# Feed-forward hidden tile moved from the permanent pool into staged pools, with a four-part split of the hidden dimension and deeper weight staging

A Trainium2 kernel in Tile, reviewed for correctness before it was run.

## The reference

~~~python
import jax, jax.numpy as jnp
from jax import lax
import numpy as np
D_MODEL = 2048
BATCH = 1
SEQ = 256
DEPTH = 2
CHUNK = 64
EPS = 1e-6
N_EVEN = (DEPTH + 1) // 2
N_ODD = DEPTH // 2
GMLP_BLOCK = 128
A_HEADS = 8
A_HEAD_DIM = D_MODEL // 2 // A_HEADS
D_A = A_HEADS * A_HEAD_DIM
POOL_WINDOWS = (2, 4, 8, 16)
B_GROUPS = len(POOL_WINDOWS)
B_GROUP_DIM = D_MODEL // 2 // B_GROUPS
D_B = B_GROUPS * B_GROUP_DIM
C_HEADS = 16
Q_LORA = 512
KV_LORA = 512
NOPE_DIM = 128
ROPE_DIM = 64
V_DIM = 128
ROPE_THETA = 10000.0
Q_BLOCK = 128
D_FF = -(-8 * D_MODEL // (3 * 256)) * 256
kernel_name = "hybrid_gmlp_pool_mla_stream_trunk"
def rmsnorm(x, g):
    xf = x.astype(jnp.float32)
    y = xf * lax.rsqrt(jnp.mean(xf * xf, axis=-1, keepdims=True) + EPS)
    return (y * g.astype(jnp.float32)).astype(x.dtype)
def apply_rope(x, cos, sin):
    xf = x.astype(jnp.float32)
    half = x.shape[-1] // 2
    x1, x2 = xf[..., :half], xf[..., half:]
    return jnp.concatenate([x1 * cos - x2 * sin, x2 * cos + x1 * sin], axis=-1).astype(x.dtype)
def gmlp_mixer(uv, g_v, w_s, b_s):
    B_, S_, _ = uv.shape
    uv = jax.nn.gelu(uv)
    u, v = uv[..., :D_A], uv[..., D_A:]
    v = rmsnorm(v, g_v)
    nb = S_ // GMLP_BLOCK
    v = v.reshape(B_, nb, GMLP_BLOCK, A_HEADS, A_HEAD_DIM)
    pos_chunk = jnp.arange(GMLP_BLOCK) // CHUNK
    mask = (pos_chunk[None, :] <= pos_chunk[:, None]).astype(w_s.dtype)
    w = w_s * mask[None]
    mix = jnp.einsum('hts,bnshd->bnthd', w, v) + jnp.swapaxes(b_s, 0, 1)[None, None, :, :, None]
    return u * mix.reshape(B_, S_, D_A)
def multi_scale_pool(z, w_pool, scale):
    B_, S_, _ = z.shape
    zg = z.reshape(B_, S_, B_GROUPS, B_GROUP_DIM)
    cs = jnp.cumsum(zg.astype(jnp.float32), axis=1)
    cs = jnp.pad(cs, ((0, 0), (1, 0), (0, 0), (0, 0)))
    t1 = jnp.arange(1, S_ + 1)
    outs = []
    for g, win in enumerate(POOL_WINDOWS):
        c = cs[:, :, g]
        lo = jnp.pad(c, ((0, 0), (win - 1, 0), (0, 0)))[:, :S_]
        cnt = jnp.minimum(t1, win).astype(jnp.float32)[None, :, None]
        outs.append((c[:, 1:] - lo) / cnt)
    pooled = jnp.stack(outs, axis=2)
    d = (pooled - zg.astype(jnp.float32)).astype(z.dtype)
    y = jnp.einsum('bsgc,gcd->bsgd', d, w_pool).reshape(B_, S_, D_B)
    return y * scale
def mla(h, w_in_c, g_cq, g_ckv, w_uq, w_ukv, w_out_c, cos, sin):
    B_, S_, _ = h.shape
    p = h @ w_in_c
    c_q = p[..., :Q_LORA]
    c_kv = p[..., Q_LORA:Q_LORA + KV_LORA]
    k_rope = apply_rope(p[..., Q_LORA + KV_LORA:], cos, sin)
    q = (rmsnorm(c_q, g_cq) @ w_uq).reshape(B_, S_, C_HEADS, NOPE_DIM + ROPE_DIM)
    q_nope = q[..., :NOPE_DIM]
    q_rope = apply_rope(q[..., NOPE_DIM:], cos[:, None, :], sin[:, None, :])
    kv = (rmsnorm(c_kv, g_ckv) @ w_ukv).reshape(B_, S_, C_HEADS, NOPE_DIM + V_DIM)
    k_nope, v = kv[..., :NOPE_DIM], kv[..., NOPE_DIM:]
    nq = S_ // Q_BLOCK
    key_chunk = jnp.arange(S_) // CHUNK
    sm_scale = (NOPE_DIM + ROPE_DIM) ** -0.5
    def to_blocks(t):
        return jnp.moveaxis(t.reshape(B_, nq, Q_BLOCK, *t.shape[2:]), 1, 0)
    def attend(args):
        qn, qr, blk = args
        s = (jnp.einsum('bqhd,bkhd->bhqk', qn, k_nope)
             + jnp.einsum('bqhr,bkr->bhqk', qr, k_rope)).astype(jnp.float32) * sm_scale
        q_chunk = (blk * Q_BLOCK + jnp.arange(Q_BLOCK)) // CHUNK
        mask = key_chunk[None, :] <= q_chunk[:, None]
        s = jnp.where(mask[None, None], s, -jnp.inf)
        pr = jax.nn.softmax(s, axis=-1).astype(v.dtype)
        return jnp.einsum('bhqk,bkhd->bqhd', pr, v)
    o = lax.map(attend, (to_blocks(q_nope), to_blocks(q_rope), jnp.arange(nq)))
    o = jnp.moveaxis(o, 0, 1).reshape(B_, S_, C_HEADS * V_DIM)
    return o @ w_out_c
def swiglu(h, w_gate, w_up, w_down):
    return (jax.nn.silu(h @ w_gate) * (h @ w_up)) @ w_down
def setup_inputs(seed: int = 0) -> dict:
    key = jax.random.key(seed)
    ks = jax.random.split(key, 24)
    f32 = jnp.float32
    def w(k, shape, fan_in):
        return jax.random.normal(k, shape, f32) * (fan_in ** -0.5)
    def gain(k, shape):
        return 1.0 + 0.05 * jax.random.normal(k, shape, f32)
    return {
        'x': jax.random.normal(ks[0], (BATCH, SEQ, D_MODEL), f32),
        'g_mix': gain(ks[1], (DEPTH, D_MODEL)),
        'g_ffn': gain(ks[2], (DEPTH, D_MODEL)),
        'g_final': gain(ks[3], (D_MODEL,)),
        'w_in_ab': w(ks[4], (N_EVEN, D_MODEL, 2 * D_A + D_B), D_MODEL),
        'g_v': gain(ks[5], (N_EVEN, D_A)),
        'w_s': w(ks[6], (N_EVEN, A_HEADS, GMLP_BLOCK, GMLP_BLOCK), GMLP_BLOCK),
        'b_s': 1.0 + 0.1 * jax.random.normal(ks[7], (N_EVEN, A_HEADS, GMLP_BLOCK), f32),
        'w_pool': w(ks[8], (N_EVEN, B_GROUPS, B_GROUP_DIM, B_GROUP_DIM), B_GROUP_DIM),
        'pool_scale': 1.0 + 0.1 * jax.random.normal(ks[9], (N_EVEN, D_B), f32),
        'w_out_ab': w(ks[10], (N_EVEN, D_A + D_B, D_MODEL), D_A + D_B),
        'w_in_c': w(ks[11], (N_ODD, D_MODEL, Q_LORA + KV_LORA + ROPE_DIM), D_MODEL),
        'g_cq': gain(ks[12], (N_ODD, Q_LORA)),
        'g_ckv': gain(ks[13], (N_ODD, KV_LORA)),
        'w_uq': w(ks[14], (N_ODD, Q_LORA, C_HEADS * (NOPE_DIM + ROPE_DIM)), Q_LORA),
        'w_ukv': w(ks[15], (N_ODD, KV_LORA, C_HEADS * (NOPE_DIM + V_DIM)), KV_LORA),
        'w_out_c': w(ks[16], (N_ODD, C_HEADS * V_DIM, D_MODEL), C_HEADS * V_DIM),
        'w_gate': w(ks[17], (DEPTH, D_MODEL, D_FF), D_MODEL),
        'w_up': w(ks[18], (DEPTH, D_MODEL, D_FF), D_MODEL),
        'w_down': w(ks[19], (DEPTH, D_FF, D_MODEL), D_FF),
    }
def reference(x, g_mix, g_ffn, g_final, w_in_ab, g_v, w_s, b_s, w_pool, pool_scale, w_out_ab,
              w_in_c, g_cq, g_ckv, w_uq, w_ukv, w_out_c, w_gate, w_up, w_down):
    S_ = x.shape[1]
    pos = jnp.arange(S_, dtype=jnp.float32)
    inv_freq = ROPE_THETA ** (-jnp.arange(0, ROPE_DIM, 2, dtype=jnp.float32) / ROPE_DIM)
    ang = pos[:, None] * inv_freq[None, :]
    cos, sin = jnp.cos(ang), jnp.sin(ang)
    for layer in range(DEPTH):
        i = layer // 2
        h = rmsnorm(x, g_mix[layer])
        if layer % 2 == 0:
            p = h @ w_in_ab[i]
            a = gmlp_mixer(p[..., :2 * D_A], g_v[i], w_s[i], b_s[i])
            b = multi_scale_pool(p[..., 2 * D_A:], w_pool[i], pool_scale[i])
            mix = jnp.concatenate([a, b], axis=-1) @ w_out_ab[i]
        else:
            mix = mla(h, w_in_c[i], g_cq[i], g_ckv[i], w_uq[i], w_ukv[i], w_out_c[i], cos, sin)
        x = x + mix
        x = x + swiglu(rmsnorm(x, g_ffn[layer]), w_gate[layer], w_up[layer], w_down[layer])
    return rmsnorm(x, g_final)
_drawn_inputs = setup_inputs
def setup_inputs(seed=0):
    import zlib
    import numpy as np
    out = dict(_drawn_inputs(seed))
    spreads = {}
    factors = {'g_v': 3.106, 'g_cq': 8.0, 'g_ckv': 6.845}
    for name, (base, spread) in spreads.items():
        noise = np.random.default_rng([zlib.crc32(name.encode()), seed]).standard_normal(out[name].shape)
        drawn = base * np.exp(spread * noise) if base else spread * noise
        out[name] = __import__('jax').numpy.asarray(drawn.astype(out[name].dtype))
    for name, factor in factors.items():
        out[name] = (out[name] * factor).astype(out[name].dtype)
    return out
~~~

## The kernel before

This version passed the check below.

~~~python
from contextlib import ExitStack
import concourse.bass as bass
import concourse.tile as tile
from concourse import mybir
from concourse._compat import with_exitstack
from concourse.masks import make_identity
F32 = mybir.dt.float32
F32R = mybir.dt.float32r
AF = mybir.ActivationFunctionType
ALU = mybir.AluOpType
AX = mybir.AxisListType
P = 128
D = 2048
T = 256
KD = D // P
DFF = 5632
NF = DFF // P
PARTS = (4, 4, 3)
SEVEN = (2, 4, 6, 7)
EIGHT = tuple(j for j in range(KD // 2) if j not in SEVEN)
AHEAD = 2
EPS = 1e-6
NH = 16
SM = (128 + 64) ** -0.5
WIN = (2, 4, 8, 16)
SPLIT = 1024
@with_exitstack
def trunk(ctx: ExitStack, tc: tile.TileContext, a: dict, out: bass.AP):
    nc = tc.nc
    pool = lambda name, bufs, **kw: ctx.enter_context(tc.tile_pool(name=name, bufs=bufs, **kw))
    const = pool("const", 1)
    big = pool("big", 1)
    raws = pool("raws", 3)
    whs = pool("whs", 6)
    wls = pool("wls", 6)
    evs = pool("evs", 7)
    stat = pool("stat", 2)
    ps_mm = pool("ps_mm", 4, space=bass.MemoryType.PSUM)
    ps_sm = pool("ps_sm", 4, space=bass.MemoryType.PSUM)
    def stage(**bufs):
        st = ExitStack()
        return st, *(st.enter_context(tc.tile_pool(name=n, bufs=b)) for n, b in bufs.items())
    def ev(shape, dtype=F32):
        return evs.tile([P, *shape], dtype, name="ev")
    x = big.tile([P, 2, D], F32, name="x")
    xs = big.tile([P, KD, 2 * T], F32R, name="xs")
    pending = []
    gains = const.tile([P, a["gains"].shape[1]], F32, name="gains")
    nc.scalar.dma_start(out=gains, in_=a["gains"])
    cnt = const.tile([P, 16], F32, name="cnt")
    g_at = {}
    at = 0
    for name, n in GAINS:
        g_at[name] = at
        at += n
    def gain(name, i):
        return gains[:, g_at[name] + i:g_at[name] + i + 1]
    ones = const.tile([P, P], F32, name="ones")
    nc.vector.memset(ones, 1.0)
    ident = const.tile([P, P], F32, name="ident")
    make_identity(nc, ident)
    mhalf = const.tile([P, 2], F32, name="mhalf")
    nc.vector.memset(mhalf, -0.5)
    half = const.tile([P, 2], F32, name="half")
    nc.vector.memset(half, 0.5)
    warm = const.tile([P, 1], F32, name="warm")
    nc.scalar.activation(out=warm, in_=ones[:, 0:1], func=AF.Gelu_apprx_tanh)
    ps = ps_sm.tile([P, 512], F32, name="sm")
    for _ in range(10):
        nc.tensor.matmul(ps[:, :P], lhsT=ones, rhs=ones, start=True, stop=True)
    def split_weights(src, n):
        raw = raws.tile([P, 2 * SPLIT], F32, name="raw")
        nc.sync.dma_start(out=raw[:, :n], in_=src)
        return split_raw(raw, n)
    def split_raw(raw, n, step=SPLIT):
        parts = []
        for o in range(0, n, step):
            m = min(step, n - o)
            wh = whs.tile([P, SPLIT], F32R, name="wh")
            wl = wls.tile([P, SPLIT], F32R, name="wl")
            nc.scalar.activation(out=wh[:, :m], in_=raw[:, o:o + m], func=AF.Copy)
            nc.vector.tensor_tensor(out=wl[:, :m], in0=raw[:, o:o + m], in1=wh[:, :m].bitcast(F32), op=ALU.subtract)
            parts.append((wh, wl, m))
        return parts
    def column(w, nk, moving):
        ps = ps_mm.tile([P, 2 * T], F32, name="mm")
        k = 0
        for o in range(0, nk * P, 2 * SPLIT):
            n = min(2 * SPLIT, nk * P - o)
            for wh, wl, m in split_weights(w[:, o:o + n], n):
                for j in range(m // P):
                    product(ps, wh[:, j * P:(j + 1) * P], wl[:, j * P:(j + 1) * P], moving[:, k, :], k == 0, k == nk - 1)
                    k += 1
                    if k % 4 == 0:
                        next_pending()
        return ps
    def next_pending(n=1):
        for _ in range(min(n, len(pending))):
            pending.pop(0)()
    def product(ps, wh, wl, mv, first, last):
        if last and not first:
            nc.tensor.matmul(ps[:, :T], lhsT=wl, rhs=mv[:, :T], start=False, stop=False)
            nc.tensor.matmul(ps, lhsT=wh, rhs=mv, start=False, stop=True)
        else:
            nc.tensor.matmul(ps, lhsT=wh, rhs=mv, start=first, stop=False)
            nc.tensor.matmul(ps[:, :T], lhsT=wl, rhs=mv[:, :T], start=False, stop=last)
    def short_product(ps, wh, wl, mv, first, last):
        nc.tensor.matmul(ps[:, :T], lhsT=wh, rhs=mv[:, :T], start=first, stop=False)
        nc.tensor.matmul(ps[:, :T], lhsT=wh, rhs=mv[:, T:], start=False, stop=False)
        nc.tensor.matmul(ps[:, :T], lhsT=wl, rhs=mv[:, :T], start=False, stop=last)
    def columns(w, nk, nm, moving):
        per = (2 * SPLIT) // (nk * P)
        for m0 in range(0, nm, per):
            n = min(per, nm - m0)
            parts = split_weights(w[:, m0 * nk * P:(m0 + n) * nk * P], n * nk * P)
            for i in range(n):
                ps = ps_mm.tile([P, 2 * T], F32, name="mm")
                for k in range(nk):
                    o = (i * nk + k) * P
                    wh, wl, _ = parts[o // SPLIT]
                    s = slice(o % SPLIT, o % SPLIT + P)
                    short_product(ps, wh[:, s], wl[:, s], moving[:, k, :], k == 0, k == nk - 1)
                yield m0 + i, ps[:, :T]
    def gather_halves(ps):
        c = ev([T])
        nc.scalar.activation(out=c, in_=ps[:, T:], func=AF.Copy)
        s = ev([T])
        nc.vector.tensor_tensor(out=s, in0=ps[:, :T], in1=c, op=ALU.add)
        return s
    def split_into(dst, src, scale=None):
        if scale is None:
            nc.scalar.activation(out=dst[:, :T], in_=src, func=AF.Copy)
            nc.vector.tensor_tensor(out=dst[:, T:], in0=src, in1=dst[:, :T].bitcast(F32), op=ALU.subtract)
        else:
            nc.scalar.activation(out=dst[:, :T], in_=src, func=AF.Copy, scale=scale)
            nc.vector.scalar_tensor_tensor(out=dst[:, T:], in0=src, scalar=scale, in1=dst[:, :T].bitcast(F32),
                                           op0=ALU.mult, op1=ALU.subtract)
    def add_square(acc, src, first):
        if first:
            nc.scalar.activation(out=acc, in_=src, func=AF.Square)
        else:
            sq = ev([T])
            nc.scalar.activation(out=sq, in_=src, func=AF.Square)
            nc.vector.tensor_tensor(out=acc, in0=acc, in1=sq, op=ALU.add)
    def rstd_of(accs, n):
        ps = ps_sm.tile([P, 512], F32, name="sm")
        for t in range(2):
            for i, acc in enumerate(accs):
                nc.tensor.matmul(ps[:, t:t + 1], lhsT=acc[:, t * P:(t + 1) * P], rhs=ones[:, 0:1], start=i == 0, stop=i == len(accs) - 1)
        v = stat.tile([P, 2], F32, name="rstd_v")
        nc.vector.tensor_scalar(out=v, in0=ps[:, :2], scalar1=1.0 / n, scalar2=EPS, op0=ALU.mult, op1=ALU.add)
        tok = stat.tile([P, 2], F32, name="rtok")
        nc.gpsimd.tensor_tensor(out=tok, in0=v, in1=mhalf, op=ALU.pow)
        return tok
    def spread(tok):
        ps = ps_sm.tile([P, 512], F32, name="sm")
        for t in range(2):
            nc.tensor.matmul(ps[:, t * P:(t + 1) * P], lhsT=tok[:, t:t + 1].broadcast_to([P, P]), rhs=ident, start=True, stop=True)
        return ps[:, :T]
    def kept(ps, scale=1.0):
        r = qpool.tile([P, T], F32, name="rstd")
        nc.scalar.activation(out=r, in_=ps, func=AF.Copy, scale=scale)
        return r
    def token_product(ps, hi, lo, wh, wl, first, last):
        nc.tensor.matmul(ps, lhsT=hi, rhs=wh, start=first, stop=False)
        nc.tensor.matmul(ps, lhsT=hi, rhs=wl, start=False, stop=False)
        nc.tensor.matmul(ps, lhsT=lo, rhs=wh, start=False, stop=last)
    def block(parts, i):
        wh, wl, _ = parts[i // 2]
        s = slice(i % 2 * 512, i % 2 * 512 + 512)
        return wh[:, s], wl[:, s]
    def token_halves(nk, moving, evict, chunks):
        held = []
        for t in range(2):
            ps = ps_mm.tile([P, 512], F32, name="mm")
            for k in range(nk):
                if t == 0 and k % 4 == 0:
                    held.append(next(chunks))
                hi = moving[:, k, t * P:(t + 1) * P]
                lo = moving[:, k, T + t * P:T + (t + 1) * P]
                token_product(ps, hi, lo, *block(held[k // 4], k % 4), k == 0, k == nk - 1)
            evict(t, ps)
    def token_major(w, k0, nk, blocks, moving, evict, chunks=None):
        for c in blocks:
            pss = [ps_mm.tile([P, 512], F32, name="mm") for _ in range(2)]
            for i in range(0, nk, 4):
                if chunks is None:
                    parts = split_weights(w[c, :, (k0 + i) * 512:(k0 + i + 4) * 512], 2048)
                else:
                    parts = next(chunks)
                for k in range(i, i + 4):
                    wh, wl = block(parts, k - i)
                    for t in range(2):
                        hi = moving[:, k, t * P:(t + 1) * P]
                        lo = moving[:, k, T + t * P:T + (t + 1) * P]
                        token_product(pss[t], hi, lo, wh, wl, k == 0, k == nk - 1)
                next_pending(2)
            evict(c, pss)
    def turned(src, put):
        pt = ps_sm.tile([P, 512], F32, name="sm")
        for j in range(2):
            for t in range(2):
                o = j * T + t * P
                nc.tensor.transpose(pt[:, o:o + P], src(t, j), ident)
        put(pt)
    def into_trunk(w, k0, nk, moving, g, sums, chunks=None, scaled=None):
        def turn(m, src):
            def put(pt):
                for j in range(2):
                    split_into(xs[:, m + j, :], pt[:, j * T:(j + 1) * T], gain(g, m + j))
            def put_pair(pt):
                xg = ev([2, T])
                for j in range(2):
                    nc.scalar.activation(out=xg[:, j, :], in_=pt[:, j * T:(j + 1) * T], func=AF.Copy, scale=gain(g, m + j))
                seven = m // 2 in SEVEN
                if seven:
                    a11, a21, a12, a22 = xg[:, 0, :P], xg[:, 0, P:], xg[:, 1, :P], xg[:, 1, P:]
                    f = ev([3, P])
                    s1, s2, s4 = (f[:, i, :] for i in range(3))
                    nc.vector.tensor_tensor(out=s1, in0=a21, in1=a22, op=ALU.add)
                    nc.vector.tensor_tensor(out=s2, in0=s1, in1=a11, op=ALU.subtract)
                    nc.vector.tensor_tensor(out=a21, in0=a11, in1=a21, op=ALU.subtract)
                    nc.vector.tensor_tensor(out=s4, in0=a12, in1=s2, op=ALU.subtract)
                nc.scalar.activation(out=xs[:, m:m + 2, :T], in_=xg, func=AF.Copy)
                nc.vector.tensor_tensor(out=xs[:, m:m + 2, T:], in0=xg, in1=xs[:, m:m + 2, :T].bitcast(F32), op=ALU.subtract)
                if not seven:
                    return
                q = scaled["forms"][:, SEVEN.index(m // 2), :, :, :]
                nc.scalar.activation(out=q[:, 0, :, :], in_=f, func=AF.Copy)
                nc.vector.tensor_tensor(out=q[:, 1, :, :], in0=f, in1=q[:, 0, :, :].bitcast(F32), op=ALU.subtract)
            turned(src, put_pair if scaled else put)
        def turn_scaled(c):
            xn = []
            def two(m):
                for t in range(2 if m == 0 else 0):
                    e = ev([512])
                    nc.scalar.activation(out=e, in_=x[:, t, c * 512:(c + 1) * 512], func=AF.Copy, scale=scaled["by"][:, t:t + 1])
                    xn.append(e)
                turn(4 * c + m, lambda t, j: xn[t][:, (m + j) * P:(m + j + 1) * P])
            pending.extend([lambda: two(0), lambda: two(2)])
        def evict(c, pss):
            s = slice(c * 512, (c + 1) * 512)
            for t in range(2):
                nc.vector.tensor_tensor(out=x[:, t, s], in0=pss[t], in1=x[:, t, s], op=ALU.add)
            if g is None:
                return
            for t in range(2):
                sq = ev([512])
                nc.scalar.activation(out=sq, in_=x[:, t, s], func=AF.Square, accum_out=sums[:, t, c:c + 1])
            if g == "final":
                for t in range(2):
                    nc.vector.tensor_tensor(out=x[:, t, s], in0=x[:, t, s], in1=gfin[:, s], op=ALU.mult)
            elif scaled is None:
                for m in (4 * c, 4 * c + 2):
                    pending.append(lambda m=m: turn(m, lambda t, j: x[:, t, (m + j) * P:(m + j + 1) * P]))
            elif c == 2:
                scaled["by"], scaled["back"] = trunk_rstd(sums[:, :, :3], 1536, back=True)
                for b in range(3):
                    turn_scaled(b)
            elif c == 3:
                turn_scaled(3)
        if g != "final":
            token_major(w, k0, nk, range(4), moving, evict, chunks)
            return
        def finish(t, ps):
            s = slice(1536, 2048)
            y = x[:, t, s]
            nc.vector.tensor_tensor(out=y, in0=ps, in1=y, op=ALU.add)
            sq = ev([512])
            nc.scalar.activation(out=sq, in_=y, func=AF.Square, accum_out=sums[:, t, 3:4])
            v = stat.tile([P, 1], F32, name="rstd_s")
            nc.vector.tensor_reduce(out=v, in_=sums[:, t, :], axis=AX.X, op=ALU.add)
            nc.vector.tensor_scalar(out=v, in0=v, scalar1=1.0 / D, scalar2=EPS, op0=ALU.mult, op1=ALU.add)
            r = stat.tile([P, 1], F32, name="rtok")
            nc.gpsimd.tensor_tensor(out=r, in0=v, in1=mhalf[:, 0:1], op=ALU.pow)
            for c in (0, 2, 1, 3):
                z = x[:, t, c * 512:(c + 1) * 512]
                if c < 2:
                    nc.scalar.activation(out=z, in_=z, func=AF.Copy, scale=r)
                elif c == 2:
                    nc.vector.tensor_scalar(out=z, in0=z, scalar1=r, scalar2=None, op0=ALU.mult)
                else:
                    nc.vector.scalar_tensor_tensor(out=z, in0=z, scalar=r, in1=gfin[:, s], op0=ALU.mult, op1=ALU.mult)
                nc.sync.dma_start(out=out[:, t, c * 512:(c + 1) * 512], in_=z)
        token_major(w, k0, nk, range(3), moving, evict, chunks)
        token_halves(nk, moving, finish, chunks)
    def trunk_rstd(sums, n=D, back=False):
        v = stat.tile([P, 2], F32, name="rstd_s")
        nc.vector.tensor_reduce(out=v, in_=sums, axis=AX.X, op=ALU.add)
        nc.vector.tensor_scalar(out=v, in0=v, scalar1=1.0 / n, scalar2=EPS, op0=ALU.mult, op1=ALU.add)
        tok = stat.tile([P, 2], F32, name="rtok")
        nc.gpsimd.tensor_tensor(out=tok, in0=v, in1=mhalf, op=ALU.pow)
        if not back:
            return tok
        inv = stat.tile([P, 2], F32, name="rback")
        nc.gpsimd.tensor_tensor(out=inv, in0=v, in1=half, op=ALU.pow)
        return tok, inv
    def hidden():
        return big.tile([P, KD, 2 * T], F32R, name="hid")
    def forms():
        return big.tile([P, len(SEVEN), 2, 3, P], F32R, name="ckv")
    gfin = None
    def token_sums():
        return stat.tile([P, 2, 4], F32, name="tsum")
    vg = big.tile([P, 2, 1024], F32, name="ckv")
    vss = stat.tile([P, 2, 2], F32, name="vss")
    sums = big.tile([P, 8 + KD, T], F32, name="hid")
    acc, sq, xin = sums[:, :4, :], sums[:, 4:8, :], sums[:, 8:, :]
    pss = [[ps_mm.tile([P, 512], F32, name="mm") for t in range(2)] for c in range(2)]
    for k0 in range(0, KD, 2):
        raw = raws.tile([P, 2 * SPLIT], F32, name="raw")
        if k0 == 0:
            for k in range(2):
                nc.sync.dma_start(out=xin[:, k, :], in_=a["x"][:, k, :])
                for c in range(2 * k, 2 * k + 2):
                    nc.sync.dma_start(out=raw[:, c * 512:(c + 1) * 512], in_=a["w_v0"][0][:, c * 512:(c + 1) * 512])
        else:
            nc.sync.dma_start(out=xin[:, k0:k0 + 2, :], in_=a["x"][:, k0:k0 + 2, :])
            nc.sync.dma_start(out=raw, in_=a["w_v0"][k0 // 2])
        step = SPLIT if k0 else 512
        for k in (k0, k0 + 1):
            split_into(xs[:, k, :], xin[:, k, :], gain("mix0", k))
            parts = split_raw(raw[:, (k - k0) * 1024:(k - k0 + 1) * 1024], 1024, step)
            for c in range(2):
                wh, wl, _ = parts[c * 512 // step]
                s = slice(c * 512 % step, c * 512 % step + 512)
                for t in range(2):
                    hi = xs[:, k, t * P:(t + 1) * P]
                    lo = xs[:, k, T + t * P:T + (t + 1) * P]
                    nc.tensor.matmul(pss[c][t], lhsT=hi, rhs=wh[:, s], start=k == 0, stop=False)
                    nc.tensor.matmul(pss[c][t], lhsT=hi, rhs=wl[:, s], start=False, stop=False)
                    nc.tensor.matmul(pss[c][t], lhsT=lo, rhs=wh[:, s], start=False, stop=k == KD - 1)
        if k0 % 4 == 2:
            xk = xin[:, k0 - 2:k0 + 2, :]
            if k0 == 2:
                nc.scalar.activation(out=acc, in_=xk, func=AF.Square)
            else:
                nc.scalar.activation(out=sq, in_=xk, func=AF.Square)
                nc.vector.tensor_tensor(out=acc, in0=acc, in1=sq, op=ALU.add)
    nc.vector.tensor_tensor(out=acc[:, :2, :], in0=acc[:, :2, :], in1=acc[:, 2:, :], op=ALU.add)
    nc.vector.tensor_tensor(out=acc[:, 0, :], in0=acc[:, 0, :], in1=acc[:, 1, :], op=ALU.add)
    rtok = rstd_of([acc[:, 0, :]], D)
    rx = None
    for c in range(2):
        for t in range(2):
            s = slice(c * 512, (c + 1) * 512)
            nc.scalar.activation(out=vg[:, t, s], in_=pss[c][t], func=AF.Gelu_apprx_tanh, scale=rtok[:, t:t + 1])
            sq = ev([512])
            gone = nc.scalar.activation(out=sq, in_=vg[:, t, s], func=AF.Square, accum_out=vss[:, t, c:c + 1])
    with tc.issue_after(gone.ins):
        nc.scalar.dma_start(out=cnt, in_=a["cnt"])
        nc.scalar.dma_start(out=x, in_=a["xt"])
    vv = stat.tile([P, 2], F32, name="vv")
    nc.vector.tensor_tensor(out=vv, in0=vss[:, :, 0], in1=vss[:, :, 1], op=ALU.add)
    nc.vector.tensor_scalar(out=vv, in0=vv, scalar1=1.0 / 1024, scalar2=EPS, op0=ALU.mult, op1=ALU.add)
    vr = stat.tile([P, 2], F32, name="vr")
    nc.gpsimd.tensor_tensor(out=vr, in0=vv, in1=mhalf, op=ALU.pow)
    for t in range(2):
        nc.vector.tensor_scalar(out=vg[:, t, :], in0=vg[:, t, :], scalar1=vr[:, t:t + 1], scalar2=None, op0=ALU.mult)
    PAD = 16
    st, att, qpool = stage(att=1, qpool=2)
    pa = att.tile([P, 2, PAD + T], F32, name="pa")
    pb = att.tile([P, 2, PAD + T], F32, name="pb")
    nc.vector.memset(pa[:, :, :PAD], 0.0)
    nc.vector.memset(pb[:, :, :PAD], 0.0)
    ab = hidden()
    diff = big.tile([P, 4, 2 * T], F32R, name="sums")
    def pool_group(g, z):
        cur, step = z, 1
        for nxt in (pa, pb, pa, pb)[:g + 1]:
            nc.vector.tensor_tensor(out=nxt[:, :, PAD:], in0=cur[:, :, PAD:], in1=cur[:, :, PAD - step:PAD + T - step], op=ALU.add)
            cur, step = nxt, 2 * step
        win = WIN[g]
        d = att.tile([P, 2, T], F32, name="dd")
        nc.vector.scalar_tensor_tensor(out=d, in0=cur[:, :, PAD:], scalar=1.0 / win, in1=z[:, :, PAD:], op0=ALU.mult, op1=ALU.subtract)
        h = stat.tile([P, 2, 16], F32, name="head")
        for i in range(2):
            nc.vector.tensor_tensor(out=h[:, i, :win], in0=cur[:, i, PAD:PAD + win], in1=cnt[:, :win], op=ALU.mult)
            nc.vector.tensor_tensor(out=d[:, i, :win], in0=h[:, i, :win], in1=z[:, i, PAD:PAD + win], op=ALU.subtract)
            split_into(diff[:, 2 * (g % 2) + i, :], d[:, i, :])
    def pool_product(g):
        parts = split_weights(a["w_pool"][:, g * 512:(g + 1) * 512], 512)
        wh, wl, _ = parts[0]
        for i in range(2):
            ps = ps_mm.tile([P, 2 * T], F32, name="mm")
            for k in range(2):
                s = slice((i * 2 + k) * P, (i * 2 + k + 1) * P)
                short_product(ps, wh[:, s], wl[:, s], diff[:, 2 * (g % 2) + k, :], k == 0, k == 1)
            m = 2 * g + i
            split_into(ab[:, 8 + m, :], ps[:, :T], gain("pool", m))
    for g in range(4):
        z = qpool.tile([P, 2, PAD + T], F32, name="qn")
        nc.vector.memset(z[:, :, :PAD], 0.0)
        for i in range(2):
            ps = column(a["w_z0"][2 * g + i], KD, xs)
            if rx is None:
                rx = kept(spread(rtok))
            s = gather_halves(ps)
            nc.vector.tensor_tensor(out=z[:, i, PAD:], in0=s, in1=rx, op=ALU.mult)
        pool_group(g, z)
        if g:
            pool_product(g - 1)
    for m in range(8):
        wb = ev([2, P])
        nc.scalar.dma_start(out=wb, in_=a["w_s"][m])
        nc.gpsimd.memset(wb[64:128, 0, 0:64], 0.0)
        ps = column(a["w_u0"][m], KD, xs)
        if m == 1:
            pool_product(3)
        s = gather_halves(ps)
        nc.vector.tensor_tensor(out=s, in0=s, in1=rx, op=ALU.mult)
        u = ev([T])
        nc.scalar.activation(out=u, in_=s, func=AF.Gelu_apprx_tanh)
        mix = ps_sm.tile([P, 512], F32, name="sm")
        for t in range(2):
            nc.tensor.matmul(mix[:, t * P:(t + 1) * P], lhsT=vg[:, t, m * P:(m + 1) * P], rhs=wb[:, 0, :], start=True, stop=True)
        y = ev([T])
        for t in range(2):
            nc.vector.scalar_tensor_tensor(out=y[:, t * P:(t + 1) * P], in0=mix[:, t * P:(t + 1) * P], scalar=gain("v", m),
                                           in1=wb[:, 1, :], op0=ALU.mult, op1=ALU.add)
        nc.vector.tensor_tensor(out=y, in0=y, in1=u, op=ALU.mult)
        split_into(ab[:, m, :], y)
    st.close()
    sums, scaled = token_sums(), {"forms": forms()}
    into_trunk(a["w_o0"], 0, KD, ab, "ffn0", sums, scaled=scaled)
    def quad_seven(raw):
        sums = big.tile([P, 2048], F32, name="sums")
        sub = lambda out, p, q: nc.vector.tensor_tensor(out=out, in0=p, in1=q, op=ALU.subtract)
        b = [raw[:, i * 512:(i + 1) * 512] for i in range(4)]
        t1, t3, t2, t4 = (sums[:, i * 512:(i + 1) * 512] for i in range(4))
        sub(sums[:, :1024], raw[:, 512:1536], raw[:, :1024])
        parts = split_raw(raw[:, 1024:], 1024)
        nc.vector.tensor_tensor(out=t2, in0=t3, in1=b[0], op=ALU.add)
        sub(t4, b[3], t2)
        parts += split_raw(raw[:, :512], 512)
        parts += split_raw(sums[:, :1024], 1024)
        parts += split_raw(sums[:, 1024:], 1024)
        return dict(zip(("b22", "b21", "b11", "", "t1", "t3", "t2", "t4"), (block(parts, i) for i in range(8))))
    def quad_eight(raw, wl, high):
        parts = split_raw(raw, SPLIT)
        wh = high.tile([P, SPLIT], F32R, name="whx")
        nc.scalar.activation(out=wh, in_=raw[:, SPLIT:], func=AF.Copy)
        parts.append((wh, wl, SPLIT))
        return dict(zip(("b11", "b12", "b22", "b21"), (block(parts, i) for i in range(4))))
    def chunks_of(layer, low, high):
        wgu, wd = a[f"w_gu{layer}"], a[f"w_d{layer}"]
        todo = []
        at = 0
        for n in PARTS:
            for c in range(at, at + n):
                for j in range(KD // 2):
                    todo.append((wgu[c, j], "seven" if j in SEVEN else "eight"))
            for c in range(4):
                for i in range(0, 4 * n, 4):
                    todo.append((wd[c, :, (4 * at + i) * 512:(4 * at + i + 4) * 512], "plain"))
            at += n
        def load(src, kind):
            raw = raws.tile([P, 2 * SPLIT], F32, name="raw")
            nc.sync.dma_start(out=raw, in_=src)
            if kind != "eight":
                return raw, kind, None
            wl = low.tile([P, SPLIT], F32R, name="wlx")
            nc.scalar.activation(out=wl, in_=raw[:, SPLIT:], func=AF.Copy, scale=-1.0)
            nc.gpsimd.dma_start(out=wl, in_=src[:, SPLIT:], accum_op=ALU.add)
            return raw, kind, wl
        def split(raw, kind, wl):
            if kind == "plain":
                return split_raw(raw, 2 * SPLIT)
            return quad_seven(raw) if kind == "seven" else quad_eight(raw, wl, high)
        loaded, ready = [], []
        for n in range(len(todo)):
            while len(ready) <= AHEAD and (todo or loaded):
                while todo and len(loaded) < 2:
                    loaded.append(load(*todo.pop(0)))
                ready.append(split(*loaded.pop(0)))
            yield ready.pop(0)
    def feed_forward(layer, sums, scaled, g_next):
        forms = scaled["forms"]
        f = None
        after = token_sums()
        at = 0
        st, hds, low, high = stage(hds=2, low=2, high=1)
        chunks = chunks_of(layer, low, high)
        copy = lambda ps: (e := ev([512]), nc.scalar.activation(out=e, in_=ps, func=AF.Copy))[0]
        add = lambda out, p, q: nc.vector.tensor_tensor(out=out, in0=p, in1=q, op=ALU.add)
        for part, n in enumerate(PARTS):
            hid = hidden()
            for c in range(n):
                c11, c12, c21, c22 = (ps_mm.tile([P, 512], F32, name="mm") for _ in range(4))
                open_ = set()
                def sum_into(ps, left, right, last):
                    token_product(ps, *left, *right, id(ps) not in open_, last)
                    open_.add(id(ps))
                for j in range(KD // 2):
                    w = next(chunks)
                    lasting = j == KD // 2 - 1
                    x11, x21, x12, x22 = ((xs[:, k, t * P:(t + 1) * P], xs[:, k, T + t * P:T + (t + 1) * P])
                                          for k in (2 * j, 2 * j + 1) for t in range(2))
                    if j not in SEVEN:
                        for xk, bg, bu in (((x11, x21), "b11", "b12"), ((x12, x22), "b21", "b22")):
                            for x_t, pg, pu in ((xk[0], c11, c12), (xk[1], c21, c22)):
                                sum_into(pg, x_t, w[bg], False)
                                sum_into(pu, x_t, w[bu], pu is c22 and xk[0] is x12 and j == EIGHT[-1])
                    else:
                        if j == SEVEN[0]:
                            p1, p6, p5, p7 = (ps_sm.tile([P, 512], F32, name="sm") for _ in range(4))
                        q = forms[:, SEVEN.index(j)]
                        s1, s2, s4 = ((q[:, 0, i, :], q[:, 1, i, :]) for i in range(3))
                        sum_into(c11, x12, w["b21"], lasting)
                        sum_into(c12, s4, w["b22"], lasting)
                        sum_into(p1, x11, w["b11"], lasting)
                        sum_into(p5, s1, w["t1"], lasting)
                        sum_into(p7, x21, w["t3"], lasting)
                        sum_into(c21, x22, w["t4"], lasting)
                        sum_into(p6, s2, w["t2"], lasting)
                    if j == SEVEN[0] - 1:
                        next_pending(len(pending))
                    if j == EIGHT[-1]:
                        e22 = copy(c22)
                if f is None:
                    f = stat.tile([P, 2], F32, name="factor")
                    nc.vector.tensor_tensor(out=f, in0=trunk_rstd(sums), in1=scaled["back"], op=ALU.mult)
                e11, e12, e21, u2 = copy(c11), copy(c12), copy(c21), copy(p6)
                u4 = ev([512])
                add(e11, p1, e11)
                add(u2, p1, u2)
                add(u4, p5, u2)
                add(u2, p7, u2)
                add(e21, u2, e21)
                add(u2, p5, u2)
                add(e12, u4, e12)
                add(e22, u2, e22)
                hd = []
                for t, (g, u) in enumerate(((e11, e12), (e21, e22))):
                    nc.scalar.activation(out=g, in_=g, func=AF.Silu, scale=f[:, t:t + 1])
                    h = hds.tile([P, 512], F32, name="hd")
                    nc.vector.scalar_tensor_tensor(out=h, in0=u, scalar=f[:, t:t + 1], in1=g, op0=ALU.mult, op1=ALU.mult)
                    hd.append(h)
                for m in (0, 2):
                    def put(pt, hid=hid, m=4 * c + m):
                        pair = hid[:, m:m + 2, :]
                        src = pt.rearrange("p (j t) -> p j t", j=2)
                        nc.scalar.activation(out=pair[:, :, :T], in_=src, func=AF.Copy)
                        nc.vector.tensor_tensor(out=pair[:, :, T:], in0=src, in1=pair[:, :, :T].bitcast(F32), op=ALU.subtract)
                    pending.append(lambda m=m, hd=hd, put=put: turned(lambda t, j: hd[t][:, (m + j) * P:(m + j + 1) * P], put))
            final = part == len(PARTS) - 1
            if final and g_next == "final":
                nonlocal gfin
                gfin = big.tile([P, D], F32, name="sums")
                nc.scalar.dma_start(out=gfin, in_=a["g_final"].broadcast_to([P, D]))
            into_trunk(None, 0, 4 * n, hid, g_next if final else None, after, chunks)
            at += n
        st.close()
        return after
    sums = feed_forward(0, sums, scaled, "mix1")
    def rotated(s):
        y = ev([T])
        for f, t in ((slice(0, 64), slice(64, 128)), (slice(64, 128), slice(0, 64))):
            nc.vector.tensor_tensor(out=y[t], in0=s[f], in1=rope_s[f], op=ALU.mult)
        u = ev([T])
        nc.vector.tensor_tensor(out=u, in0=s, in1=rope_c, op=ALU.mult)
        return u, y
    os_ = hidden()
    cq = big.tile([P, 4, 2 * T], F32R, name="sums")
    ckv = big.tile([P, 4, 2 * T], F32R, name="ckv")
    st, att, qpool = stage(att=1, qpool=2)
    rope_c = att.tile([P, T], F32, name="rope_c")
    rope_s = att.tile([P, T], F32, name="rope_s")
    nc.scalar.dma_start(out=rope_c, in_=a["rope_c"])
    nc.scalar.dma_start(out=rope_s, in_=a["rope_s"])
    kz = att.tile([P, 2, T], F32, name="dd")
    nc.vector.memset(kz, 0.0)
    acc_kv = att.tile([P, T], F32, name="pa")
    rx = None
    for m in range(4):
        ps = column(a["w_ckv"][m], KD, xs)
        if m == 0:
            first, tok = ps, trunk_rstd(sums)
            continue
        if m == 1:
            rx = kept(spread(tok))
        for i, p in ((0, first), (1, ps)) if m == 1 else ((m, ps),):
            s = gather_halves(p)
            nc.vector.tensor_tensor(out=s, in0=s, in1=rx, op=ALU.mult)
            split_into(ckv[:, i, :], s, gain("ckv", i))
            add_square(acc_kv, s, i == 0)
    s = gather_halves(column(a["w_kr"], KD, xs))
    nc.vector.tensor_tensor(out=s, in0=s, in1=rx, op=ALU.mult)
    u, y = rotated(s)
    for b in range(4):
        r = slice(32 * b, 32 * b + 32)
        nc.vector.tensor_tensor(out=kz[r, b % 2, :], in0=u[r], in1=y[r], op=ALU.add)
    acc_q = att.tile([P, T], F32, name="pb")
    for m in range(4):
        ps = column(a["w_cq"][m], KD, xs)
        if m == 1:
            rkv_tok = rstd_of([acc_kv], 512)
        if m == 2:
            rkv = kept(spread(rkv_tok))
        s = gather_halves(ps)
        nc.vector.tensor_tensor(out=s, in0=s, in1=rx, op=ALU.mult)
        split_into(cq[:, m, :], s, gain("cq", m))
        add_square(acc_q, s, m == 0)
    kv = big.tile([P, 2 * NH * T], F32, name="xs")
    kn = kv[:, :NH * T].rearrange("p (h t) -> p h t", h=NH)
    vt = kv[:, NH * T:].rearrange("p (t c) -> p t c", t=2)
    for m, ps in columns(a["w_kn"], 4, NH, ckv):
        nc.vector.tensor_tensor(out=kn[:, m, :], in0=ps, in1=rkv, op=ALU.mult)
        if m == 2:
            tok = rstd_of([acc_q], 512)
        if m == 3:
            rqs = kept(spread(tok), SM)
    def evict_v1(c, pss):
        for t in range(2):
            nc.scalar.activation(out=vt[:, t, c * 512:(c + 1) * 512], in_=pss[t], func=AF.Copy, scale=rkv_tok[:, t:t + 1])
    token_major(a["w_v1"], 0, 4, range(4), ckv, evict_v1)
    def scores(h, qn, qr):
        ps = ps_sm.tile([P, 512], F32, name="sm")
        for t in range(2):
            o, n = (0, P) if t == 0 else (P, T)
            q = slice(t * P, (t + 1) * P)
            nc.tensor.matmul(ps[:, o:o + n], lhsT=qn[:, h % 2, q], rhs=kn[:, h, :n], start=True, stop=False)
            nc.tensor.matmul(ps[:, o:o + n], lhsT=qr[:, q], rhs=kz[:, h % 2, :n], start=False, stop=True)
        nc.vector.memset(ps[:64, 64:128], -3.0e38)
        nc.vector.memset(ps[:64, 320:384], -3.0e38)
        mx = stat.tile([P, 2], F32, name="mx")
        nc.vector.tensor_reduce(out=mx[:, 0:1], in_=ps[:, 0:P], axis=AX.X, op=ALU.max, negate=True)
        nc.vector.tensor_reduce(out=mx[:, 1:2], in_=ps[:, P:P + T], axis=AX.X, op=ALU.max, negate=True)
        pr = att.tile([P, 384], F32, name=("pa", "pb")[h % 2])
        sm = stat.tile([P, 2], F32, name="sm")
        nc.scalar.activation(out=pr[:, 0:P], in_=ps[:, 0:P], func=AF.Exp, bias=mx[:, 0:1], accum_out=sm[:, 0:1])
        nc.scalar.activation(out=pr[:, P:384], in_=ps[:, P:384], func=AF.Exp, bias=mx[:, 1:2], accum_out=sm[:, 1:2])
        rs = stat.tile([P, 2], F32, name="rsum")
        nc.vector.reciprocal(out=rs, in_=sm)
        nc.scalar.activation(out=pr[:, 0:P], in_=pr[:, 0:P], func=AF.Copy, scale=rs[:, 0:1])
        nc.scalar.activation(out=pr[:, P:384], in_=pr[:, P:384], func=AF.Copy, scale=rs[:, 1:2])
        return pr
    def transposed(pr):
        pt = ps_sm.tile([P, 512], F32, name="sm")
        for i in range(3):
            nc.tensor.transpose(pt[:, i * P:(i + 1) * P], pr[:, i * P:(i + 1) * P], ident)
        prt = ev([384])
        nc.scalar.activation(out=prt, in_=pt[:, :384], func=AF.Copy)
        return prt
    def values(h, prt):
        o = ps_sm.tile([P, 512], F32, name="sm")
        nc.tensor.matmul(o[:, :T], lhsT=vt[:, 0, h * P:(h + 1) * P], rhs=prt[:, 0:T], start=True, stop=False)
        nc.tensor.matmul(o[:, P:T], lhsT=vt[:, 1, h * P:(h + 1) * P], rhs=prt[:, T:384], start=False, stop=True)
        split_into(os_[:, h, :], o[:, :T])
    q_tiles = columns(a["w_q"], 4, 24, cq)
    queries, probs = {}, {}
    for p in range(10):
        if p < 8:
            qn = qpool.tile([P, 2, T], F32, name="qn")
            qr = qpool.tile([P, T], F32, name="qr")
        prt = {}
        for i in range(3):
            if p < 8:
                m, ps = next(q_tiles)
                if i < 2:
                    nc.vector.tensor_tensor(out=qn[:, i, :], in0=ps, in1=rqs, op=ALU.mult)
                else:
                    s = ev([T])
                    nc.vector.tensor_tensor(out=s, in0=ps, in1=rqs, op=ALU.mult)
                    u, y = rotated(s)
                    nc.vector.tensor_tensor(out=qr, in0=u, in1=y, op=ALU.add)
                    queries[p] = qn, qr
            if i < 2 and p >= 2:
                prt[i] = transposed(probs.pop(2 * p - 4 + i))
            if i < 2 and 1 <= p < 9:
                probs[2 * p - 2 + i] = scores(2 * p - 2 + i, *queries[p - 1])
            if i > 0 and p >= 2:
                values(2 * p - 4 + i - 1, prt[i - 1])
    st.close()
    sums, scaled = token_sums(), {"forms": forms()}
    xs = big.tile([P, KD, 2 * T], F32R, name="xs")
    into_trunk(a["w_o1"], 0, KD, os_, "ffn1", sums, scaled=scaled)
    feed_forward(1, sums, scaled, "final")
GAINS = [("mix0", 16), ("mix1", 16), ("ffn0", 16), ("ffn1", 16), ("v", 8), ("pool", 8), ("cq", 4), ("ckv", 4)]
def _laid_out(i):
    import numpy as np
    def tiles(w):
        k, m = w.shape
        return np.ascontiguousarray(w.reshape(k // P, P, m // P, P).transpose(2, 1, 0, 3))
    def rows(w):
        return np.ascontiguousarray(tiles(w).transpose(1, 0, 2, 3).reshape(P, -1))
    def wide(w):
        k, m = w.shape
        return np.ascontiguousarray(w.reshape(k // P, P, m // 512, 512).transpose(2, 1, 0, 3).reshape(m // 512, P, -1))
    def flat(t):
        return t.reshape(t.shape[0], P, -1)
    def gain(v):
        return v.reshape(-1, P).T
    o = {}
    o["x"] = np.ascontiguousarray(i["x"][0].T.reshape(KD, P, T).transpose(1, 0, 2))
    parts = {"mix0": i["g_mix"][0], "mix1": i["g_mix"][1], "ffn0": i["g_ffn"][0], "ffn1": i["g_ffn"][1],
             "v": i["g_v"][0], "pool": i["pool_scale"][0], "cq": i["g_cq"][0], "ckv": i["g_ckv"][0]}
    o["gains"] = np.ascontiguousarray(np.concatenate([gain(parts[n]) for n, _ in GAINS], axis=1))
    w = i["w_in_ab"][0]
    o["w_u0"], o["w_v0"], o["w_z0"] = flat(tiles(w[:, :1024])), w[:, 1024:2048], flat(tiles(w[:, 2048:]))
    b = np.broadcast_to(i["b_s"][0][:, None, :], (8, P, P))
    o["w_v0"] = np.ascontiguousarray(o["w_v0"].reshape(KD // 2, 2, P, 1024).transpose(0, 2, 1, 3).reshape(KD // 2, P, -1))
    o["w_s"] = np.ascontiguousarray(np.stack([i["w_s"][0].transpose(0, 2, 1), b], axis=2))
    o["w_pool"] = np.ascontiguousarray(np.concatenate([rows(i["w_pool"][0, g]) for g in range(4)], axis=1))
    o["w_o0"] = wide(i["w_out_ab"][0])
    o["g_final"] = i["g_final"][None, :]
    o["xt"] = np.ascontiguousarray(i["x"][0].reshape(2, P, D).transpose(1, 0, 2))
    w = i["w_in_c"][0]
    o["w_cq"], o["w_ckv"] = flat(tiles(w[:, :512])), flat(tiles(w[:, 512:1024]))
    o["w_kr"] = flat(tiles(np.concatenate([w[:, 1024:1056]] * 2 + [w[:, 1056:]] * 2, axis=1)))[0]
    w = i["w_uq"][0].reshape(512, NH, 192)
    cols = []
    for p in range(8):
        cols += [w[:, 2 * p, :128], w[:, 2 * p + 1, :128], *(w[:, h, f:f + 32] for f in (128, 160) for h in (2 * p, 2 * p + 1))]
    o["w_q"] = rows(np.concatenate(cols, axis=1))
    w = i["w_ukv"][0].reshape(512, NH, 256)
    o["w_kn"] = rows(w[:, :, :128].reshape(512, -1))
    o["w_v1"] = wide(w[:, :, 128:].reshape(512, -1))
    o["w_o1"] = wide(i["w_out_c"][0])
    for l in range(2):
        g, u = (i[n][l].reshape(KD // 2, 2, P, DFF // 512, 512) for n in ("w_gate", "w_up"))
        o[f"w_gu{l}"] = np.ascontiguousarray(np.stack([g[:, 0], u[:, 0], u[:, 1], g[:, 1]]).transpose(3, 1, 2, 0, 4)).reshape(DFF // 512, KD // 2, P, -1)
        o[f"w_d{l}"] = wide(i["w_down"][l])
    t = np.arange(T, dtype=np.float32)
    inv = np.float32(10000.0) ** (-np.arange(0, 64, 2, dtype=np.float32) / np.float32(64))
    ang = (t[:, None] * inv[None, :]).astype(np.float32).T
    o["rope_c"] = np.ascontiguousarray(np.tile(np.cos(ang), (4, 1)))
    o["rope_s"] = np.ascontiguousarray(np.concatenate([np.sin(ang)] * 2 + [-np.sin(ang)] * 2))
    o["cnt"] = np.ascontiguousarray(np.broadcast_to(1.0 / np.arange(1, 17, dtype=np.float32), (P, 16)))
    return o
def kernel(**inputs):
    import numpy as np
    import concourse.bacc as bacc
    from concourse.bass_utils import run_bass_kernel_spmd
    laid = _laid_out({k: np.asarray(v) for k, v in inputs.items()})
    nc = bacc.Bacc("TRN2", target_bir_lowering=False, num_devices=1)
    arrays, args = {}, {}
    for name, v in laid.items():
        arrays[f"in_{name}"] = v
        args[name] = nc.dram_tensor(f"in_{name}", v.shape, mybir.dt.from_np(v.dtype), kind="ExternalInput").ap()
    out = nc.dram_tensor("out_0", (P, 2, D), F32, kind="ExternalOutput").ap()
    with tile.TileContext(nc) as tc:
        trunk(tc, args, out)
    r = run_bass_kernel_spmd(nc, [arrays], core_ids=[0])
    y = r.results[0]["out_0"]
    return np.ascontiguousarray(y.transpose(1, 0, 2).reshape(1, T, D))
~~~

## The change

The hidden activations used to hold 32 KiB per partition of the permanent `big` pool for the whole kernel. The change puts that tile in a `held` pool that is opened and closed around each phase. It cuts the feed-forward into parts of 3, 3, 3 and 2 blocks, so the tile there needs only 12 column groups. The space gained goes to three `low` and three `high` buffers, so that the split halves of the "eight" weight chunks can be prepared further ahead of the matmuls.

~~~diff
--- before.py
+++ after.py
@@ -14,9 +14,9 @@
 T = 256
 KD = D // P
 DFF = 5632
 NF = DFF // P
-PARTS = (4, 4, 3)
+PARTS = (3,3,3,2)
 SEVEN = (2, 4, 6, 7)
 EIGHT = tuple(j for j in range(KD // 2) if j not in SEVEN)
 AHEAD = 2
 EPS = 1e-6
@@ -294,18 +294,19 @@
             return tok
         inv = stat.tile([P, 2], F32, name="rback")
         nc.gpsimd.tensor_tensor(out=inv, in0=v, in1=half, op=ALU.pow)
         return tok, inv
-    def hidden():
-        return big.tile([P, KD, 2 * T], F32R, name="hid")
+    def hidden(pool, n=KD):
+        return pool.tile([P, n, 2 * T], F32R, name="hid")
     def forms():
         return big.tile([P, len(SEVEN), 2, 3, P], F32R, name="ckv")
     gfin = None
     def token_sums():
         return stat.tile([P, 2, 4], F32, name="tsum")
+    held, held_pool = stage(held=1)
     vg = big.tile([P, 2, 1024], F32, name="ckv")
     vss = stat.tile([P, 2, 2], F32, name="vss")
-    sums = big.tile([P, 8 + KD, T], F32, name="hid")
+    sums = held_pool.tile([P, 8 + KD, T], F32, name="hid")
     acc, sq, xin = sums[:, :4, :], sums[:, 4:8, :], sums[:, 8:, :]
     pss = [[ps_mm.tile([P, 512], F32, name="mm") for t in range(2)] for c in range(2)]
     for k0 in range(0, KD, 2):
         raw = raws.tile([P, 2 * SPLIT], F32, name="raw")
@@ -362,9 +363,9 @@
     pa = att.tile([P, 2, PAD + T], F32, name="pa")
     pb = att.tile([P, 2, PAD + T], F32, name="pb")
     nc.vector.memset(pa[:, :, :PAD], 0.0)
     nc.vector.memset(pb[:, :, :PAD], 0.0)
-    ab = hidden()
+    ab = hidden(held_pool)
     diff = big.tile([P, 4, 2 * T], F32R, name="sums")
     def pool_group(g, z):
         cur, step = z, 1
         for nxt in (pa, pb, pa, pb)[:g + 1]:
@@ -422,8 +423,9 @@
         split_into(ab[:, m, :], y)
     st.close()
     sums, scaled = token_sums(), {"forms": forms()}
     into_trunk(a["w_o0"], 0, KD, ab, "ffn0", sums, scaled=scaled)
+    held.close()
     def quad_seven(raw):
         sums = big.tile([P, 2048], F32, name="sums")
         sub = lambda out, p, q: nc.vector.tensor_tensor(out=out, in0=p, in1=q, op=ALU.subtract)
         b = [raw[:, i * 512:(i + 1) * 512] for i in range(4)]
@@ -478,14 +480,14 @@
         forms = scaled["forms"]
         f = None
         after = token_sums()
         at = 0
-        st, hds, low, high = stage(hds=2, low=2, high=1)
+        st, held_pool, hds, low, high = stage(held=1, hds=2, low=3, high=3)
         chunks = chunks_of(layer, low, high)
         copy = lambda ps: (e := ev([512]), nc.scalar.activation(out=e, in_=ps, func=AF.Copy))[0]
         add = lambda out, p, q: nc.vector.tensor_tensor(out=out, in0=p, in1=q, op=ALU.add)
         for part, n in enumerate(PARTS):
-            hid = hidden()
+            hid = hidden(held_pool, 4 * PARTS[0])
             for c in range(n):
                 c11, c12, c21, c22 = (ps_mm.tile([P, 512], F32, name="mm") for _ in range(4))
                 open_ = set()
                 def sum_into(ps, left, right, last):
@@ -559,9 +561,10 @@
             nc.vector.tensor_tensor(out=y[t], in0=s[f], in1=rope_s[f], op=ALU.mult)
         u = ev([T])
         nc.vector.tensor_tensor(out=u, in0=s, in1=rope_c, op=ALU.mult)
         return u, y
-    os_ = hidden()
+    held, held_pool = stage(held=1)
+    os_ = hidden(held_pool)
     cq = big.tile([P, 4, 2 * T], F32R, name="sums")
     ckv = big.tile([P, 4, 2 * T], F32R, name="ckv")
     st, att, qpool = stage(att=1, qpool=2)
     rope_c = att.tile([P, T], F32, name="rope_c")
@@ -674,8 +677,9 @@
     st.close()
     sums, scaled = token_sums(), {"forms": forms()}
     xs = big.tile([P, KD, 2 * T], F32R, name="xs")
     into_trunk(a["w_o1"], 0, KD, os_, "ffn1", sums, scaled=scaled)
+    held.close()
     feed_forward(1, sums, scaled, "final")
 GAINS = [("mix0", 16), ("mix1", 16), ("ffn0", 16), ("ffn1", 16), ("v", 8), ("pool", 8), ("cq", 4), ("ckv", 4)]
 def _laid_out(i):
     import numpy as np
~~~

## The check

The check is the build for the chip, then a run in the instruction-level simulator with its race detector on. The run must end, and the outputs must be finite and agree with the reference within bounds. The ways it can end:

A. it passes
B. a data race: two accesses to the same memory (SBUF, PSUM or DRAM) that nothing orders, a PSUM bank conflict among them
C. a semaphore race: a wait that different increments can meet, or an increment or clear that is not ordered with a wait and can change what the wait sees
D. deadlock or hang: instructions wait on each other for ever, whether the build finds the cycle, the simulator stops, or the run times out
E. NaN or inf turns up in an output or on the way
F. wrong values: finite, but they differ from the reference by more than the check allows
G. a read of memory that was never written or still holds another tile's data, or an access out of bounds
H. the build refuses the kernel: no space, an operand or instruction that the hardware rules do not allow, or a check of the builder such as low-precision accumulation
I. the chip stops the program with an error

## The review, before the run

**Part split.** `PARTS = (3,3,3,2)` sums to 11 = 5632/512. `chunks_of` and `feed_forward` walk the same tuple. Each part yields 8n gate/up chunks and 4n down chunks. `token_major` takes n chunks per block, and in the last part `token_halves` takes 2. Counts agree.

**Pending writes into `hid`.** The last block of a part leaves two closures that write groups 4(n-1)..4n-1.
- `token_major` reads groups 0..3, then `next_pending(2)` runs both closures, and only then come the later groups.
- For n=3 groups 8..11 are written before i=8. For n=2 groups 4..7 are written before i=4.
- Earlier blocks drain at `j == SEVEN[0] - 1`. The last part writes and reads only 8 of the 12 groups, so nothing unwritten is read.

**`xs` turns.** With nk=8, "mix1" leaves two closures after the last block. `column` pops one at k=4 and one at k=8, before it reads groups 12..15. Safe.

**Pool lifetimes.** `st.close()` precedes `held.close()` in both mixers, so closing is last-in, first-out. No closure pending at a close touches `ab`, `os_`, `hid` or `hd`. Staged pools already reused closed regions before the change, and Tile orders the new writes after the old readers. `held_pool` inside `feed_forward` is a local, and the `pool` parameter of `hidden` only shadows the lambda.

**Slots and PSUM.** `whs`, `wls`, `raws`, `evs` and the two four-bank PSUM pools are unchanged. `low` and `high` only gain slots. `token_halves` now holds 2 plain chunks instead of 3. No new cycle appears.

**Numerics.** The down product is added to `x` in four sums instead of three. That is harmless in fp32.

**SBUF space** deserves the least trust. KiB per partition during `feed_forward`:
- `big`: x 16, xs 32, ckv tag 12 (`forms` is 4·2·3·128·4 B), sums 8. Total 68.
- `raws` 3·8 = 24, `whs` 6·4 = 24, `wls` 24, `evs` 7·2 = 14. Running total 154.
- `held` 12·512·4 B = 24, `hds` 2·2 = 4, `low` 3·4 = 12, `high` 3·4 = 12. Stage total 52.

That makes 206 KiB before the small pools.

`const` is 352+64+512+512 B plus three tiny tiles. With each tile padded to 32 B per partition it is 1536 B. `stat` has thirteen tags with two buffers each: twelve of 32 B and `head` of 128 B, so 1024 B. Together they take 2.5 KiB.

The total is 208.5 KiB. The Trainium skill's SBUF page gives 224 KiB active less 16 KiB of DMA-descriptor scratch, about 208 KiB usable. The request is about 512 B too large. Without padding the sum would be 212,916 B against the 212,992 B that 208 KiB comes to. That is a margin of 76 B, which any builder constant in SBUF could consume.

The old version checks the arithmetic. Its `big` was 100 KiB and its stage 4+8+4 = 16 KiB, 204.5 KiB in all, and it built. The change saves 8 KiB (32 to 24), but `low=3` adds 4 and `high=3` adds 8. The net is +4 KiB against about 3.5 KiB of slack.

The mixer phases fit: 156.5 + 32 + about 15 = 203.5 KiB. The first `feed_forward` is therefore where the pools cannot all be placed, and the build should stop there for lack of space.

What could save it is smaller tile padding or a slightly larger usable size than the documented figure. If it builds, nothing else found would make it fail.

Chances: A 23%, B 1%, C 1%, D 2%, E 0%, F 1%, G 1%, H 71%, I 0%.

Forecast: H

## The result

The version was refused by the build.

~~~text
ValueError: Not enough space for pool "high" with 12 kb per partition, max_allocated=0 in MemoryType.SB. There was 11.34375 kb per partition left
  Pool allocated at kernel.py:42
  line 747, in kernel: trunk(tc, args, out)
~~~

## The repair

A later version passed the same check. Against the failing version:

~~~diff
--- before.py
+++ after.py
@@ -481,7 +481,7 @@
         f = None
         after = token_sums()
         at = 0
-        st, held_pool, hds, low, high = stage(held=1, hds=2, low=3, high=3)
+        st, held_pool, hds, low, high = stage(held=1, hds=2, low=3, high=2)
         chunks = chunks_of(layer, low, high)
         copy = lambda ps: (e := ev([512]), nc.scalar.activation(out=e, in_=ps, func=AF.Copy))[0]
         add = lambda out, p, q: nc.vector.tensor_tensor(out=out, in0=p, in1=q, op=ALU.add)
~~~

## Why

The fault is in the line that opens the feed-forward stage: `st, held_pool, hds, low, high = stage(held=1, hds=2, low=3, high=3)`. Together with the permanent pools, it asks for more SBUF per partition than the build hands out.

**What takes space besides `high`, in KiB per partition:**
- `big` is 68. `x` is 16 and `xs` is 32. The `ckv` tag is 12, sized by `forms` (4·2·3·128·4 B). The `sums` tag is 8.
- `raws` is 24, `whs` 24, `wls` 24 and `evs` 14, which brings the total to 154.
- `held` is 24 (12 groups of 512 floats), `hds` is 4 and `low` is 3·4 = 12, which brings it to 194.
- `const` and `stat` come on top, at about 2.5 by the tile shapes with 32-byte padding.

`high` then needs three tiles of `SPLIT` = 1024 floats, which is 12 KiB. The message says "There was 11.34375 kb per partition left". The shortage is 0.65625 KiB, or 672 B.

**The same figure from the old version.** There `big` also held the 32 KiB `hid` tag, and the stage was `hds=2, low=2, high=1`, or 4 + 8 + 4 KiB. The change takes 32 out of `big` and puts 24 into `held`. It adds 4 to `low` and 8 to `high`, a net rise of 4 KiB. From the message, the old layout must have had 11.34375 − 12 + 4 = 3.34375 KiB free. The rise is larger than that.

The pool named is `high`, the last argument of `stage`. The printed figure fits all the other pools having their space already; when the builder places a pool is not shown.

**The repair.** Its one changed line sets `high=2`. The pool then needs 8 KiB against the 11.34375 left, and 3.34375 KiB stay free, as before the change. The version with it passed the check. It cures the fault, since the request now fits. It silences nothing. The price is one `whx` buffer fewer for `quad_eight`.

`PARTS = (3,3,3,2)`, the `hidden(pool, n=KD)` helper, the `held` stages around the two mixers and `low=3` all stay in the repaired version. They are not faults in themselves, though `low=3` takes part of the space.

By the same sums, `low=2, high=3` would also fit, with 15.34375 KiB left for 12 (not run).

**Not settled:** If the limit is 208 KiB, the printed figure leaves 2.65625 KiB for everything outside the large pools. The shapes of `const` and `stat` give 2.5 KiB. The remaining 160 B could be a builder allocation, other padding or a slightly lower limit. The message also does not say which of the two `feed_forward` calls it met. Both open the same stage over the same permanent pools.

## On a chip

As written, no program for the chip comes out, because the build refuses the allocation. The limit is not just the checker's: the Trainium skill's SBUF page gives trn2 224 KiB per partition, of which 16 KiB is reserved for DMA-descriptor scratch, and this kernel issues GpSimd DMAs that use such descriptors. What 672 B too many would overwrite if forced through is not shown.

## The review in hindsight

The review was right. The deciding step was the sum for the feed-forward stage, checked by the difference from the version that had built: "The net is +4 KiB against about 3.5 KiB of slack." The message puts that slack at 3.34375 KiB. The rise of 4 KiB does not depend on the small tiles. The slack does, so the comparison gives the same 512 B as the absolute total and is not an independent proof.

The absolute total was less exact. The review put the request "about 512 B too large", and the tool's shortage is 672 B. Its figure for `const` and `stat` is 160 B below what the message implies if the limit is 208 KiB. That did not change the sign. The unpadded variant, with its "margin of 76 B", was the one estimate that stayed below 208 KiB, and the review rightly did not rely on it.

It named the first `feed_forward` as the place. The message names only the pool `high`, which both calls open, so that detail is neither confirmed nor refuted.

## What to carry to other kernels

When a change moves a tile between pools and spends the space on more buffers, compute the net change for the phase with the largest total, and compare it with the slack that the last version that built had in that phase. Here 8 KiB were freed and 12 KiB spent, against 3.34375 KiB of slack. Count the small constant and statistics pools with their padding, because a margin under 1 KiB is decided by them. Take the usable size as about 208 KiB per partition on trn2, not the full 224.
